# A change to a kernel

A Trainium2 kernel in raw Bass. Each change is traced through the code before it is run; then its result is given, and at the end why.

## The inputs

From the reference program:

~~~python
D_MODEL = 1024
BATCH = 1
SEQ = 1024
DEPTH = 2
N_HEADS_A = 8
HEAD_DIM_A = 64
ROPE_DIM_A = HEAD_DIM_A // 4
DILATED_BRANCHES = ((128, 1), (512, 4), (2048, 16))
MLA_HEADS = 8
MLA_NOPE = 64
MLA_ROPE = 32
MLA_V = 64
MLA_Q_RANK = 256
MLA_KV_RANK = 128
ROPE_THETA = 500000.0
Q_BLOCK = 128
MIX_A = N_HEADS_A * HEAD_DIM_A
MIX_B = MLA_HEADS * MLA_V
ATTN_IN = 3 * MIX_A + MLA_Q_RANK + MLA_KV_RANK + MLA_ROPE
D_INNER = 2 * D_MODEL
SSD_HEADDIM = 64
SSD_HEADS = D_INNER // SSD_HEADDIM
SSD_GROUPS = 4
D_STATE = 128
D_CONV = 4
CHUNK = 256
XBC_DIM = D_INNER + 2 * SSD_GROUPS * D_STATE
SSD_IN = D_INNER + XBC_DIM + SSD_HEADS
N_GROUPS = 4
EXPERTS_PER_GROUP = 8
N_EXPERTS = N_GROUPS * EXPERTS_PER_GROUP
TOP_K_IN_GROUP = 2
D_EXPERT = 512
MOE_BLOCK = 128
NORM_EPS = 1e-6
kernel_name = 'hybrid_dilated_mla_ssd_hmoe'
~~~

The reference program's inputs, by name, type and shape:

~~~text
x: float32 [1, 1024, 1024]
positions: int32 [1, 1024]
attn_norm: float32 [1, 1024]
w_in_attn: float32 [1, 1024, 1952]
mla_q_norm: float32 [1, 256]
w_uq: float32 [1, 256, 768]
mla_kv_norm: float32 [1, 128]
w_ukv: float32 [1, 128, 1024]
w_out_attn: float32 [1, 1024, 1024]
ssd_norm: float32 [1, 1024]
w_in_ssd: float32 [1, 1024, 5152]
conv_w: float32 [1, 4, 3072]
conv_b: float32 [1, 3072]
dt_bias: float32 [1, 32]
a_log: float32 [1, 32]
d_skip: float32 [1, 32]
gate_norm: float32 [1, 2048]
w_out_ssd: float32 [1, 2048, 1024]
moe_norm: float32 [2, 1024]
w_group: float32 [2, 1024, 4]
b_group: float32 [2, 4]
w_router: float32 [2, 1024, 32]
b_router: float32 [2, 32]
w_gate: float32 [2, 32, 1024, 512]
w_up: float32 [2, 32, 1024, 512]
w_down: float32 [2, 32, 512, 1024]
final_norm: float32 [1024]
~~~

## The kernel

This version passes the check below. Parts that the changes do not touch are left out, as marked.

~~~python
import math
from contextlib import ExitStack
import numpy as np
import concourse.bass as bass
from concourse import mybir
F32 = mybir.dt.float32
I32 = mybir.dt.int32
F32R = mybir.dt.float32r
ALU = mybir.AluOpType
ACT = mybir.ActivationFunctionType
AX = mybir.AxisListType
P = 128
D = 1024
S = 1024
NT = S // P
# ... lines 16 to 34 left out
NBLK = NE + 2 * S // P
# ... lines 36 to 50 left out
NFREQ = ROPE_A + ROPE_B
C_ID = 0
C_FREQ = C_ID + P
C_EARLY = C_FREQ + NFREQ
C_MASKA = C_EARLY
C_MASKB = C_MASKA + S
C_UPPER = C_MASKB + S
C_STRICT = C_UPPER + P
C_ONES = C_STRICT + P
C_IOTA = C_ONES + P
C_TOK = C_IOTA + P
C_DESC = C_TOK + 2 * NT
C_GDESC = C_DESC + EPG
C_BLK = C_GDESC + NG
NC_ = C_BLK + (NBLK - NE)
def constants():
    c = np.zeros((P, NC_), np.float32)
    c[:, C_ID:C_ID + P] = np.eye(P)
    q = np.arange(P)[:, None]
    dist = q + (S - P) - np.arange(S)[None, :]
    many = sum(((dist >= 0) & (dist <= w) & (dist % d == 0)).astype(np.float64) for w, d in BRANCHES)
    c[:, C_MASKA:C_MASKA + S] = np.where(many > 0, -np.log(np.maximum(many, 1)), -NEG)
    c[:, C_MASKB:C_MASKB + S] = np.where(dist >= 0, 0.0, -NEG)
    i = np.arange(P)[None, :]
    c[:, C_UPPER:C_UPPER + P] = q <= i
    c[:, C_STRICT:C_STRICT + P] = q < i
    c[:, C_ONES:C_ONES + P] = 1.0
    c[:, C_IOTA:C_IOTA + P] = i
    c[:, C_TOK:C_TOK + 2 * NT] = q + P * np.arange(2 * NT)[None, :] - NO_ROW
    def frequencies(rot):
        return (np.float32(THETA) ** (-np.arange(0, rot, 2, dtype=np.float32) / np.float32(rot))).astype(np.float32)
    c[:, C_FREQ:C_FREQ + NFREQ] = np.concatenate([s * frequencies(rot) for rot in (ROPE_A, ROPE_B) for s in (-1, 1)])
    c[:, C_DESC:C_DESC + EPG] = EPG - np.arange(EPG)
    c[:, C_GDESC:C_GDESC + NG] = NG - np.arange(NG)
    c[:, C_BLK:C_BLK + NBLK - NE] = np.arange(NBLK - NE)
    return c
PRIMED = 4
class Stage:
    spent = []
    def __init__(self, nc, name):
        self.nc, self.name, self.ctx, self.sems = nc, name, ExitStack(), []
    def __enter__(self):
        return self
    def sb(self, name, shape, dt=F32):
        return self.ctx.enter_context(self.nc.sbuf_tensor(f"{self.name}_{name}", shape, dt))
    def ps(self, name, shape, dt=F32):
        return self.ctx.enter_context(self.nc.psum_tensor(f"{self.name}_{name}", shape, dt))
    def sem(self, name):
        s = self.nc.alloc_semaphore(f"{self.name}_{name}")
        self.sems.append(s)
        return s
    def block(self, clear=True):
# ... lines 103 to 109 stand in the diff
            Stage.spent = Stage.spent + self.sems
class Names:
    pass
def bits(x):
    return x.bitcast(F32)
def split_product(nc, out, left, right, start, stop):
    (lh, ll), (rh, rl) = left, right
    nc.tensor.matmul(out, lh, rh, start=start, stop=False)
    nc.tensor.matmul(out, lh, rl, start=False, stop=False)
    return nc.tensor.matmul(out, ll, rh, start=False, stop=stop)
def keep_busy(nc, K, out, n):
    for _ in range(n):
        nc.tensor.transpose(out, K.ident, K.ident)
class Chain:
    def __init__(self, eng, sem, base=0):
        self.eng, self.sem, self.base, self.n = eng, sem, base, 0
    def __call__(self, ins):
        self.n += 1
        ins.then_inc(self.sem, 1)
        self.eng.wait_ge(self.sem, self.base + self.n)
LOW = QR + KVR + ROPE_B
BLOCKS = ((0, MIX_A), (MIX_A, MIX_A), (3 * MIX_A, LOW), (2 * MIX_A, MIX_A))
Q_BLK, K_BLK, L_BLK, V_BLK = range(4)
def project_stage(nc, K, A, F):
    UNITS = [(b, t) for b in range(len(BLOCKS)) for t in range(NT)]
    NU, NQK = len(UNITS), 2 * NT
    NW = ND * len(BLOCKS)
    RAW, RING, TOK, BANKS = 6, 9, 3, 3
    with Stage(nc, "proj") as st:
        HH, HL = (st.sb(n, [P, ND, S], F32R) for n in ("x_high", "x_low"))
        raw = [K.gain[:, j * HALF:(j + 1) * HALF] for j in range(2)] + [st.sb(f"raw{j}", [P, HALF]) for j in range(2, RAW)]
        wh, wl = ([st.sb(f"{n}{j}", [P, HALF], F32R) for j in range(RING)] for n in ("w_high", "w_low"))
        tok = [st.sb(f"tok{j}", [P, HA, DH]) for j in range(TOK)]
        cols = [st.sb(f"cols{a}", [P, HA // 2, P]) for a in range(2)]
        pos, posf = st.sb("pos", [NT, P], I32), st.sb("posf", [NT, P])
        ss, rstd = st.sb("ss", [P, NT]), st.sb("rstd", [P, NT])
        ss2, rstd2 = st.sb("ss2", [P, 2, NT]), st.sb("rstd2", [P, 2, NT])
        ta, tb = st.sb("rope_a", [P, HA, ROPE_A]), st.sb("rope_b", [P, HA, ROPE_A])
        kb = st.sb("rope_kb", [P, NT, ROPE_B])
        gains = st.sb("gain_rows", [2 * ND, P])
        junk2 = st.sb("junk2", [P, QR + KVR])
        ka = junk2[:, 0:NT * ROPE_B].rearrange("p (t n) -> p t n", n=ROPE_B)
        flat = F.low[:, :, :].rearrange("p t n -> p (t n)")
        junk, spare = flat[:, 2 * D:3 * D], st.sb("spare", [P, 1])
        ang, turns = (x[:, 0:NT * NFREQ].rearrange("p (t n) -> p t n", n=NFREQ) for x in (tok[1][:, :, :].rearrange("p h n -> p (h n)"), tok[2][:, :, :].rearrange("p h n -> p (h n)")))
        pm = [st.ps(f"pm{j}", [P, HALF]) for j in range(BANKS)]
        px = [st.ps(f"px{h}", [P, ND // 2, P]) for h in range(2)]
        pt = [st.ps(f"pt{a}", [P, HA // 2, P]) for a in range(2)]
        pp = st.ps("pp", [P, 4, P])
        consts_in, vecs_in, pos_in, rest_in, gains_out = (st.sem(n) for n in ("consts_in", "vecs_in", "pos_in", "rest_in", "gains_out"))
        x_loaded = [st.sem(f"x_loaded{t}") for t in range(NT)]
        raw_loaded = [st.sem(f"raw_loaded{j}") for j in range(RAW)]
        stored = [st.sem(f"stored{a}") for a in range(2)]
        pos_cast, pos_turned, angle, sine, gains_turned, gains_kept = (st.sem(n) for n in (
            "pos_cast", "pos_turned", "angle", "sine", "gains_turned", "gains_kept"))
        one, squares, mean, root, inverse, x_turned, x_high, x_low = (st.sem(n) for n in (
            "one", "squares", "mean", "root", "inverse", "x_turned", "x_high_ready", "x_low_ready"))
# ... lines 167 to 196 left out
        def _(sp):
# ... lines 198 to 205 left out
            def store(i):
# ... lines 207 to 209 left out
                sp.dma_start(dst[:, :, tile(t)], cols[i % 2][:, :, :]).then_inc(stored[i % 2], 16)
# ... lines 211 to 236 left out
            for a in range(2):
                sp.wait_ge(stored[a], 16 * (NQK // 2))
# ... lines 239 to 289 left out
        def _(act):
# ... lines 291 to 300 left out
            def take_root(t):
                act.wait_ge(mean, t + 1)
                nc.scalar.activation(rstd[:, t:t + 1], ss[:, t:t + 1], ACT.Sqrt).then_inc(root, 1)
# ... lines 304 to 327 left out
            nc.scalar.activation(spare[:, :], spare[:, :], ACT.Sqrt)
# ... lines 329 to 353 left out
        def _(dve):
# ... lines 355 to 360 left out
            def square(t):
# ... lines 362 to 366 left out
                V.tensor_scalar(ss[:, t:t + 1], ss[:, t:t + 1], 1.0 / D, EPS, ALU.mult, ALU.add).then_inc(mean, 1)
            def invert(t):
                dve.wait_ge(root, t + 1)
# ... lines 370 to 409 left out
            def keep(i):
                dve.wait_ge(turned, i + 1)
                if i >= 2:
                    dve.wait_ge(stored[i % 2], 16 * (i // 2))
# ... lines 414 to 442 left out
            V.memset(spare[:, :], 1.0).then_inc(one, 1)
# ... lines 444 to 617 left out
def attention_stage(nc, K, early_dma):
    PAIRS = (HA + HB) // 2
    STEPS = [(p, t) for p in range(PAIRS) for t in range(NT)]
    NS, RING, BANKS, EARLY = len(STEPS), 4, 2, HALF // P
    with Stage(nc, "att") as st:
        qk = [st.sb(f"qk{a}", [P, 4, S]) for a in range(2)]
        pr = [st.sb(f"pr{n}", [P, S]) for n in range(RING)]
# ... lines 625 to 627 left out
        sc = [st.ps(f"sc{a}", [P, S]) for a in range(2)]
# ... lines 629 to 737 left out
        def _(dve):
            def mask(s, a):
# ... lines 740 to 747 left out
                nc.vector.tensor_tensor_reduce(pr[n % RING][:, 0:w], sc[a][:, 0:w], m[:, S - w:S], 1.0, -NEG, ALU.add, ALU.min,
# ... lines 749 to 811 left out
def out_stage(nc, K, A):
    with Stage(nc, "out") as st:
        wh, wl = (st.sb(n, [P, ND, D], F32R) for n in ("w_high", "w_low"))
        oh, ol = ([st.sb(f"{n}{a}", [P, ND, P], F32R) for a in range(2)] for n in ("o_high", "o_low"))
        py = [st.ps(f"py{a}", [P, D]) for a in range(2)]
        junk, spare = st.sb("junk", [P, D]), st.sb("spare", [P, 1])
# ... lines 818 to 821 left out
        mean, root, rstd_ok = (st.sem(n) for n in ("mean", "root", "rstd_ready"))
# ... lines 823 to 848 left out
        def _(act):
# ... lines 850 to 858 left out
            nc.scalar.activation(spare[:, :], K.ones[:, 0:1], ACT.Sqrt)
# ... lines 860 to 866 left out
            act.wait_ge(mean, 1)
            nc.scalar.activation(K.rstd[:, 0:NT - 1], K.rstd[:, 0:NT - 1], ACT.Sqrt).then_inc(root, 1)
            square(NT - 1)
        @block.vector
        def _(dve):
# ... lines 872 to 882 left out
            for t in range(NT):
# ... lines 884 to 888 left out
                if t == NT - 2:
                    dve.wait_ge(squares, NT - 1)
                    V.tensor_scalar(K.rstd[:, 0:NT - 1], K.ssq[:, 0:NT - 1], 1.0 / D, EPS, ALU.mult, ALU.add).then_inc(mean, 1)
                    dve.wait_ge(root, 1)
                    V.reciprocal(K.rstd[:, 0:NT - 1], K.rstd[:, 0:NT - 1]).then_inc(rstd_ok, 1)
                    dve.wait_ge(rstd_ok, 1)
# ... lines 895 to 899 left out
def attention_layer(nc, K, A):
    with Stage(nc, "attn_layer") as outer:
        ctx, K.wo_loaded = outer.ctx, outer.sem("wo_loaded")
        def sb(name, shape):
            return ctx.enter_context(nc.sbuf_tensor(name, shape, F32))
        K.first, K.first_in = [K.gain[:, n * HALF:(n + 1) * HALF] for n in range(2)], outer.sem("first_in")
        K.kr_stored = outer.sem("shared_stored")
        K.q_stored, K.k_stored = ([outer.sem(f"{n}_stored{a}") for a in range(2)] for n in "qk")
        with ExitStack() as early:
            def tmp(name, shape, dt=F32):
                return early.enter_context(nc.sbuf_tensor(name, shape, dt))
# ... lines 911 to 916 left out
        K.B2, K.B1 = (sb(n, [P, ND, S]) for n in ("B2", "B1"))
        K.B3 = K.X
# ... lines 919 to 924 left out
def ssd_project_stage(nc, K, A):
# ... lines 926 to 928 left out
    NTILES, RAW, PAR, BANKS, RING = len(TILES), 3, range(2), 4, 3
# ... lines 930 to 952 left out
    with Stage(nc, "sproj") as st:
        raw = [K.gain[:, :], st.sb("raw1", [P, D]), K.pre[:, 4 * S + 2 * (LEFT + S):5 * S + 2 * (LEFT + S)]]
        with ExitStack() as early:
            hn = [early.enter_context(nc.sbuf_tensor(f"sproj_hn{a}", [P, D], F32))[:, :] for a in PAR]
# ... lines 957 to 961 left out
        acc, c, u = ([K.pre[:, first + a * w:first + (a + 1) * w] for a in PAR] for first, w in ((0, S), (2 * S, S), (4 * S, LEFT + S)))
# ... lines 963 to 968 left out
        ss, rstd, spare = st.sb("ss", [P, NT]), st.sb("rstd", [P, NT]), st.sb("spare", [P, 1])
# ... lines 970 to 985 left out
        squares, mean, root, inverted, scaled, x_turned, x_high, x_low, gained = (st.sem(n) for n in (
            "squares", "mean", "root", "inverted", "scaled", "x_turned", "x_high", "x_low", "gained"))
# ... lines 988 to 1011 left out
        def _(sp):
# ... lines 1013 to 1016 left out
            def rows_of(t):
                for k in PAR:
                    if t >= RING:
                        sp.wait_ge(added[k], t - RING + 1)
                    r = k * S + t * P
# ... lines 1022 to 1119 left out
        def _(act):
# ... lines 1121 to 1161 left out
            def take_root(t):
                act.wait_ge(mean, t + 1)
                nc.scalar.activation(ss[:, t:t + 1], ss[:, t:t + 1], ACT.Sqrt).then_inc(root, 1)
# ... lines 1165 to 1172 left out
            nc.scalar.activation(spare[:, :], K.ones[:, 0:1], ACT.Sqrt)
# ... lines 1174 to 1242 left out
        def _(dve):
# ... lines 1244 to 1265 left out
            def convolve(i):
# ... lines 1267 to 1272 left out
                V.tensor_scalar(acc[a][:, :], u[a][:, 0:S], tap[:, t, 0:1], None, ALU.mult).then_inc(steps, 1)
                for n in range(1, CONV):
                    dve.wait_ge(steps, (CONV - 1) * i + n)
                    last = V.scalar_tensor_tensor(out=acc[a][:, :], in0=u[a][:, n:n + S], scalar=tap[:, t, n:n + 1], in1=acc[a][:, :],
# ... lines 1277 to 1319 left out
            def average(t):
                dve.wait_ge(squares, t + 1)
                V.tensor_scalar(ss[:, t:t + 1], ss[:, t:t + 1], 1.0 / D, EPS, ALU.mult, ALU.add).then_inc(mean, 1)
            def invert(t):
                dve.wait_ge(root, t + 1)
# ... lines 1325 to 1391 left out
def scan_stage(nc, K, A, early_dma):
    GW, KT = HG * HD, HG * HD // P
    ITEMS = [(g, c) for g in range(G) for c in range(NT)]
    NI, RING, LOAD = len(ITEMS), 4, 4
    with Stage(nc, "scan") as st:
# ... lines 1397 to 1408 left out
        px, py = ([st.ps(f"{n}{a}", [P, GW]) for a in PAR] for n in ("px", "py"))
# ... lines 1410 to 1472 left out
        def _(pe):
# ... lines 1474 to 1487 left out
            def back(n):
# ... lines 1489 to 1513 left out
            for n in range(NI):
                if n + 1 < NI:
                    front(n + 1)
                back(n)
# ... lines 1518 to 1558 left out
        def _(dve):
# ... lines 1560 to 1580 left out
            def back(n):
# ... lines 1582 to 1604 left out
            for n in range(NI):
                if n + 1 < NI:
                    front(n + 1)
                back(n)
# ... lines 1609 to 1638 left out
def ssd_out_stage(nc, K, A):
# ... lines 1640 to 1642 left out
    with Stage(nc, "sout") as st:
# ... lines 1644 to 1648 left out
        py = [st.ps(f"py{a}", [P, D]) for a in range(2)]
        junk = st.sb("junk", [P, D])
        mean, root, rstd_ok, scaled, turned, high_ok, low_ok, w_high, w_low, done, added, squares, gain_in = (st.sem(n) for n in (
            "mean", "root", "rstd_ready", "scaled", "turned", "high_ready", "low_ready", "w_high_ready", "w_low_ready",
# ... lines 1653 to 1667 left out
        def _(act):
# ... lines 1669 to 1674 left out
            act.wait_ge(mean, 1)
            nc.scalar.activation(K.ss[:, :, :], K.ss[:, :, :], ACT.Sqrt).then_inc(root, 1)
# ... lines 1677 to 1695 left out
            act.wait_ge(mean, 2)
            nc.scalar.activation(K.rstd[:, 0:NT - 1], K.rstd[:, 0:NT - 1], ACT.Sqrt).then_inc(root, 1)
            square(ITEMS - 1)
        @block.vector
        def _(dve):
# ... lines 1701 to 1712 left out
            V.tensor_scalar(K.ss[:, :, :], K.ss[:, :, :], 1.0 / (DI // G), EPS, ALU.mult, ALU.add).then_inc(mean, 1)
            dve.wait_ge(root, 1)
            V.reciprocal(K.ss[:, :, :], K.ss[:, :, :]).then_inc(rstd_ok, 1)
            dve.wait_ge(rstd_ok, 1)
# ... lines 1717 to 1737 left out
            V.tensor_scalar(K.rstd[:, 0:NT - 1], K.ssq[:, 0:NT - 1], 1.0 / D, EPS, ALU.mult, ALU.add).then_inc(mean, 1)
            dve.wait_ge(root, 2)
            V.reciprocal(K.rstd[:, 0:NT - 1], K.rstd[:, 0:NT - 1]).then_inc(rstd_ok, 1)
            dve.wait_ge(rstd_ok, 2)
# ... lines 1742 to 1778 left out
def ssd_layer(nc, K, A):
    with Stage(nc, "ssd_layer") as outer:
        ctx, K.wo_loaded = outer.ctx, outer.sem("wo_loaded")
        def sb(name, shape):
            return ctx.enter_context(nc.sbuf_tensor(name, shape, F32))
        K.heads, K.ss = sb("heads", [P, 7, NT, HS]), sb("gate_ss", [P, NT, G])
        W = HG * HALF
        X = HG * HD // P * HALF
        K.pre = sb("pre", [P, W + X + 2 * (HALF + CONV - 1)])
        K.sums = K.pre[:, 0:W].rearrange("p (h n) -> p h n", n=HALF)
        K.xT = K.pre[:, W:W + X].rearrange("p (k n) -> p k n", n=HALF)
        K.bT, K.cT = (K.pre[:, W + X + n * HALF:W + X + (n + 1) * HALF] for n in range(2))
        K.first_loaded, K.first_sums = outer.sem("first_loaded"), outer.sem("first_sums")
        def first_operands(sp):
            sp.dma_start(K.bT, K.XC[DI // P, :, 0:HALF]).then_inc(K.first_loaded, 16)
            sp.dma_start(K.cT, K.XC[DI // P + G, :, 0:HALF]).then_inc(K.first_loaded, 16)
            sp.dma_start(K.xT, K.XC[0:HG * HD // P, :, 0:HALF].rearrange("k p n -> p k n")).then_inc(K.first_loaded, 16)
            sp.dma_start(K.sums, K.CSR[0:HG, 0:HALF].partition_broadcast(P)).then_inc(K.first_sums, 16)
        K.first_operands = first_operands
        with ExitStack() as early:
            K.HH, K.HL = (early.enter_context(nc.sbuf_tensor(f"ssd_{n}", [P, ND, S], F32R)) for n in ("high", "low"))
            ssd_project_stage(nc, K, A)
        K.w_out = sb("w_out", [P, DI // P // 2, D])
        K.y_first = [sb(f"y_first{a}", [P, G // 2, DI // G]) for a in range(2)]
        K.y_loaded = [outer.sem(f"y_loaded{a}") for a in range(2)]
        def out_weights(sp, k):
            if k < DI // P // 2:
                sp.dma_start(K.w_out[:, k, :], A["w_out_ssd"][k * P:(k + 1) * P, :]).then_inc(K.wo_loaded, 16)
        scan_stage(nc, K, A, out_weights)
        ssd_out_stage(nc, K, A)
def plan_stage(nc, K, A, layer, M, first_weights):
    C, T2, RING, CH = K.consts, 2 * NT, 4, 2 * P
    PACK = 4096
    HALVES = P // 2 + NL
    with Stage(nc, f"plan{layer}") as st:
        wr = st.sb("wr", [P, ND, NL])
        rstd = K.rstd
        gf = K.gain
        hn = K.hn_first + [st.sb(f"hn{a}", [P, D])[:, :] for a in range(2, RING)]
        hT = [st.sb(f"hT{a}", [P, ND, CH]) for a in range(2)]
        lt, fold = st.sb("lt", [HALVES, S]), st.sb("fold", [HALVES, NL])
        L = st.sb("L", [P, NT, NL])
        gm, gv, m1, m2, ex, den, gden = (st.sb(n, [P, NT]) for n in ("gm", "gv", "m1", "m2", "ex", "den", "gden"))
        eden = [st.sb(f"eden{k}", [P, NT]) for k in range(2)]
        goh, gt = st.sb("goh", [P, NT, NG]), st.sb("gt", [P, NT, NG])
        pick = st.sb("pick", [P, NT, EPG, NG])
        ing, et = st.sb("ing", [P, NT, EPG]), st.sb("et", [P, NT, EPG])
        oh = [st.sb(f"oh{k}", [P, NT, EPG]) for k in range(2)]
        either = st.sb("either", [P, NT, EPG])
        choice = st.sb("choice", [P, 2, NT, NE])
        both = st.sb("both", [P, NT, NE])
        before = st.sb("before", [P, NT, NE])
        cum = st.sb("cum", [P, NT, NE])
        prod = st.sb("prod", [P, 2, NT, NE])
        count, more, diag = (st.sb(n, [P, NE]) for n in ("count", "more", "diag"))
        mine = st.sb("mine", [P, 1])
        rank, extra, where, expert, start, first = (st.sb(n, [P, T2]) for n in ("rank", "extra", "where", "expert", "start", "first"))
        planf = st.sb("planf", [P, 1 + NE])
        row1, col1 = st.sb("row1", [P, T2, P]), st.sb("col1", [P, T2, NBLK])
        second = st.sb("second", [P, NBLK])
        tp = [st.ps(f"tp{a}", [P, ND, P]) for a in range(2)]
        lg = [st.ps(f"lg{a}", [P, HALF]) for a in range(2)]
# ... lines 1841 to 1848 stand in the diff
            "chain", "exp_in", "exp_done", "chosen", "counted", "mine_ready", "firsts", "one_hot", "placed", "cleared"))
        stored = [st.sem(f"stored{a}") for a in range(RING)]
        block = st.block()
        @block.sync
        def _(sp):
            for j in range(2):
                sp.dma_start(wr[:, j * (ND // 2):(j + 1) * (ND // 2), :],
                             A["w_route"][layer].rearrange("(k p j) n -> j p k n", p=P, j=2)[j]).then_inc(wr_loaded, 16)
            for s in M.primed:
                sp.sem_inc(s, PRIMED)
            for t in range(NT):
                if t >= 2:
                    sp.wait_ge(rows, t - 1)
                sp.dma_start(K.HN[t * P:(t + 1) * P, :], hn[t % RING]).then_inc(stored[t % RING], 16)
            first_weights(sp)
            for a in range(RING):
                sp.wait_ge(stored[a], 16 * (NT // RING))
        @block.gpsimd
        def _(pool):
            nc.gpsimd.memset(lt[P // 4:P // 2, :], 0.0).then_inc(lt_clear, 1)
            pool.wait_ge(lt_clear, 1)
# ... lines 1870 to 1875 stand in the diff
                if t >= 2:
                    pe.wait_ge(rows, t - 1)
                    pe.wait_ge(kept, t - 1)
                for j in range(ND):
                    last = nc.tensor.transpose(tp[t % 2][:, j, :], hn[t % RING][:, j * P:(j + 1) * P], K.ident)
                last.then_inc(turned, 1)
            def logits_of(j):
                pe.wait_ge(kept, 2 * j + 2)
                if j >= 2:
                    pe.wait_ge(lt_ok, j - 1)
                for k in range(ND):
                    first = k % 2 * P // 2
                    last = nc.tensor.matmul(lg[j % 2][first:first + NL, 0:CH], wr[:, k, :], hT[j % 2][:, k, :], start=(k < 2), stop=(k >= ND - 2))
                last.then_inc(by_expert, 1)
            def keep_busy(n):
                for _ in range(n):
                    nc.tensor.matmul(tp[0][:, 0:4, :], K.ident, C[:, C_UPPER:C_UPPER + HALF], start=True, stop=True)
            def turn_back(j):
                pe.wait_ge(lt_ok, j + 1)
                for t in (2 * j, 2 * j + 1):
                    last = nc.tensor.matmul(plogits[:, t, :], lt[:, t * P:(t + 1) * P], fold[:, :], start=True, stop=True)
                last.then_inc(logits, 1)
            turn(0)
            turn(1)
            pe.wait_ge(wr_loaded, 32)
            pe.wait_ge(fold_ok, 1)
            for j in range(NT // 2):
                if j + 1 < NT // 2:
                    turn(2 * j + 2)
                    turn(2 * j + 3)
                logits_of(j)
                if j:
                    turn_back(j - 1)
            turn_back(NT // 2 - 1)
            keep_busy(6)
            pe.wait_ge(chosen, 1)
            nc.tensor.matmul(pcum[:, 1, :, :], K.ones, both[:, :, :], start=True, stop=True)
            nc.tensor.matmul(pcum[:, 0, :, :], K.strict, both[:, :, :], start=True, stop=True).then_inc(counted, 1)
            keep_busy(2)
            pe.wait_ge(mine_ok, 1)
            nc.tensor.matmul(pfirst, mine[:, 0:1].to_broadcast([P, P]), K.strict[:, 0:NE], start=True, stop=True).then_inc(firsts, 1)
            keep_busy(8)
            for n in range(T2):
                if n % NT == 0:
                    pe.wait_ge(onehot, n // NT + 1)
                last = nc.tensor.matmul(ptab, row1[:, n, :], col1[:, n, :], start=(n == 0), stop=(n == T2 - 1))
            last.then_inc(placed, 1)
        @block.scalar
        def _(act):
            act.wait_ge(mean, 1)
            nc.scalar.activation(rstd[:, NT - 1:], rstd[:, NT - 1:], ACT.Sqrt).then_inc(root, 1)
            def keep_logits(j):
                act.wait_ge(by_expert, j + 1)
                act.wait_ge(lt_clear, 1)
# ... lines 1930 to 1946 left out
        def _(dve):
            step = Chain(dve, chain)
            V = nc.vector
            def over(x, shape, axis):
                return x.unsqueeze(axis).to_broadcast(shape)
# ... lines 1952 to 1964 left out
            V.tensor_scalar(rstd[:, NT - 1:], K.ssq[:, NT - 1:], 1.0 / D, EPS, ALU.mult, ALU.add).then_inc(mean, 1)
            V.tensor_tensor(fold[:, :], K.ident[0:HALVES, 0:NL], K.ident[0:HALVES, P // 2:P // 2 + NL], ALU.add).then_inc(fold_ok, 1)
            for t in range(2, NT):
                if t == NT - 1:
                    dve.wait_ge(root, 1)
                    V.reciprocal(rstd[:, t:], rstd[:, t:]).then_inc(rstd_ok, 1)
                    dve.wait_ge(rstd_ok, 1)
                if t >= RING:
                    dve.wait_ge(turned, t - RING + 1)
                    dve.wait_ge(stored[t % RING], 16 * (t // RING))
# ... lines 1975 to 1991 left out
            V.tensor_tensor(both[:, :, :].rearrange("p t (g e) -> p t g e", g=NG), *chosen_of(either), ALU.mult).then_inc(chosen, 1)
            V.tensor_tensor(ex[:, :], m2[:, :], m1[:, :], ALU.subtract).then_inc(expin, 1)
            for k in range(2):
                step(V.tensor_tensor(choice[:, k, :, :].rearrange("p t (g e) -> p t g e", g=NG), *chosen_of(oh[k]), ALU.mult))
            for k in range(2):
                step(V.scalar_tensor_tensor(out=expert[:, k * NT:(k + 1) * NT], in0=gden[:, :], scalar=-float(EPG), in1=eden[k][:, :],
                                            op0=ALU.mult, op1=ALU.subtract))
            step(V.tensor_scalar(expert[:, :], expert[:, :], float(NG * EPG + EPG), None, ALU.add))
            dve.wait_ge(counted, 1)
            step(V.tensor_reduce(count[:, :], pcum[:, 1, :, :].rearrange("p t e -> p e t"), AX.X, ALU.add))
            step(V.tensor_scalar(more[:, :], count[:, :], -1.0, 0.0, ALU.add, ALU.max))
            whole(more[:, :], more[:, :], P)
            V.tensor_tensor_reduce(diag[:, :], more[:, :], K.ident[:, 0:NE], 1.0, 0.0, ALU.mult, ALU.add, mine[:, :]).then_inc(mine_ok, 1)
            step(V.memset(before[:, 0, :], 0.0))
            for t in range(NT - 1):
                step(V.tensor_tensor(before[:, t + 1, :], before[:, t, :], pcum[:, 1, t, :], ALU.add))
            step(V.tensor_tensor(cum[:, :, :], before[:, :, :], pcum[:, 0, :, :], ALU.add))
            dve.wait_ge(firsts, 1)
            step(V.scalar_tensor_tensor(out=cum[:, :, :], in0=over(pfirst, [P, NT, NE], 1), scalar=float(PACK), in1=cum[:, :, :],
                                        op0=ALU.mult, op1=ALU.add))
            for k in range(2):
                step(V.tensor_tensor(prod[:, k, :, :], choice[:, k, :, :], cum[:, :, :], ALU.mult))
            step(V.tensor_reduce(rank[:, :], prod[:, :, :, :].rearrange("p k t e -> p (k t) e"), AX.X, ALU.add))
            for part, unit in ((first, PACK), (extra, P)):
                whole(part[:, :], rank[:, :], unit)
                step(V.scalar_tensor_tensor(out=rank[:, :], in0=part[:, :], scalar=-float(unit), in1=rank[:, :], op0=ALU.mult, op1=ALU.add))
            step(V.tensor_tensor(start[:, :], first[:, :], extra[:, :], ALU.add))
            step(V.scalar_tensor_tensor(out=start[:, :], in0=start[:, :], scalar=float(NE - 1), in1=expert[:, :], op0=ALU.add, op1=ALU.subtract))
            step(V.tensor_scalar(extra[:, :], extra[:, :], 0.0, None, ALU.is_gt))
            step(V.tensor_tensor(start[:, :], start[:, :], extra[:, :], ALU.mult))
            step(V.tensor_tensor(where[:, :], expert[:, :], start[:, :], ALU.add))
            for h in range(2):
                part = slice(h * NT, (h + 1) * NT)
                shape = [P, NT, NBLK]
                V.tensor_tensor(row1[:, part, :], over(C[:, C_IOTA:C_IOTA + P], [P, NT, P], 1), over(rank[:, part], [P, NT, P], 2), ALU.is_equal)
                step(V.tensor_tensor(col1[:, part, :], over(C[:, C_IOTA:C_IOTA + NBLK], shape, 1), over(where[:, part], shape, 2), ALU.is_equal))
                V.tensor_tensor(col1[:, part, :], col1[:, part, :], over(C[:, C_TOK + h * NT:C_TOK + (h + 1) * NT], shape, 2),
                                ALU.mult).then_inc(onehot, 1)
            dve.wait_ge(expd, 2)
            step(V.tensor_reduce(gv[:, :], gt[:, :, :], AX.X, ALU.add))
            step(V.tensor_scalar(den[:, :], ex[:, :], 1.0, None, ALU.add))
            step(V.tensor_tensor(den[:, :], den[:, :], gv[:, :], ALU.mult))
            step(V.reciprocal(K.weight[:, 0, :], den[:, :]))
            step(V.tensor_tensor(K.weight[:, 1, :], K.weight[:, 0, :], ex[:, :], ALU.mult))
            step(V.memset(M.tokens[:, NBLK:], NO_ROW))
            step(V.tensor_tensor(M.upto[:, :], pfirst, more[:, :], ALU.add))
            step(V.tensor_copy(planf[:, 1:1 + NE], C[:, C_IOTA:C_IOTA + NE]))
            step(V.tensor_scalar(planf[:, 0:1], M.upto[:, NE - 1:NE], 1.0, None, ALU.add))
            whole(planf[:, 0:1], planf[:, 0:1], 2)
            step(V.tensor_scalar(planf[:, 0:1], planf[:, 0:1], float(NE // 2 - 1), None, ALU.add))
            step(V.tensor_copy(M.plan[:, 0:1 + NE], planf[:, :]))
# ... lines 2043 to 2049 stand in the diff
    FK = DE // P
    PIECES, AHEAD = 12, 3
    HALF_K = ND // 2
    with Stage(nc, f"moe{layer}") as st:
        wh, wl = ([st.sb(f"{n}{j}", [P, PIECE], F32R) for j in range(SPLIT_SLOTS)] for n in ("w_high", "w_low"))
        pick, back = ([st.sb(f"{n}{a}", [P, 1], I32) for a in range(2)] for n in ("pick", "back"))
        spare, unused = st.sb("spare", [P, 4], I32), st.sb("unused", [P, 4], I32)
        xg, gathered = M.xg, M.gathered
        xh, xl = ([st.sb(f"{n}{a}", [P, ND, P], F32R) for a in range(2)] for n in ("x_high", "x_low"))
        sg, hid = st.sb("sg", [P, DE]), st.sb("hid", [P, DE])
        owner = hid[:, :].rearrange("p (b e) -> p b e", e=NE)
        ownerf = sg[:, 0:NBLK - NE]
        hh, hl = ([st.sb(f"{n}{a}", [P, FK, P], F32R) for a in range(2)] for n in ("h_high", "h_low"))
        y = [st.sb(f"y{a}", [P, D]) for a in range(2)]
        pg, pu = st.ps("pg", [P, DE]), st.ps("pu", [P, DE])
        px, ph = st.ps("px", [P, FK, P]), st.ps("ph", [P, FK, P])
        py = [st.ps(f"py{a}", [P, D]) for a in range(2)]
        w_high, w_low, w_used, x_turned, x_high, x_low = M.w_high, M.w_low, M.w_used, M.x_turned, M.x_high, M.x_low
        h_turned, h_high, h_low, silu_done, hid_ok, y_kept = M.h_turned, M.h_high, M.h_low, M.silu_done, M.hid_ok, M.y_kept
        stored = [st.sem(f"stored{a}") for a in range(2)]
        picked, ready = M.picked, M.ready
        cleared, owners, planned = (st.sem(n) for n in ("cleared", "owners", "planned"))
        block = st.block(clear=False)
        def rounds_less_one(eng):
            return eng.value_load(M.plan[0:1, 0:1], min_val=NE // 2 - 1, max_val=NBLK // 2 - 1)
        def turned_first(a):
            return py[a][:, :].rearrange("p (k n) -> p k n", n=P)
        def ahead(i, c):
            return (i, c + AHEAD) if c + AHEAD < PIECES else (i + 1, c + AHEAD - PIECES)
        @block.sync
        def _(sp):
            n = rounds_less_one(sp)
            sp.wait_ge(planned, 1)
            def expert(b):
                return sp.value_load(M.plan[0:1, bass.ds(b + 1, 1)], min_val=0, max_val=NE - 1)
            def load(i, c, e):
                j = c % RAW_SLOTS
                sp.wait_ge(w_low, i * PIECES + (c - RAW_SLOTS + 1) + PRIMED)
                sp.dma_start(M.place(c), M.piece(c, e)).then_inc(M.raw_loaded[j], 16)
            with sp.Fori(0, n) as i:
                e = [expert(i * 2), expert(i * 2 + 1)]
                for c in range(RAW_SLOTS, PIECES):
                    load(i, c, e[BLOCK_OF[c]])
                e = [expert(i * 2 + 2), expert(i * 2 + 3)]
                for c in range(RAW_SLOTS):
                    load(i + 1, c, e[BLOCK_OF[c]])
            e = [expert(n * 2), expert(n * 2 + 1)]
            for c in range(RAW_SLOTS, PIECES):
                load(n, c, e[BLOCK_OF[c]])
            if layer:
                sp.dma_start(K.gain[:, :], A["final_norm"].partition_broadcast(P)).then_inc(K.final_in, 16)
            for a in range(2):
                sp.wait_ge(stored[a], n * 16 + 32)
            for k in range(2):
                sp.dma_start(K.y_rows[k], Y[k * S:k * S + P, :]).then_inc(K.y_in[k], 16)
        @block.gpsimd
        def _(pool):
            n = rounds_less_one(pool)
            def gather(b, a, done):
                nc.gpsimd.tensor_copy(pick[a][:, :], M.tokens[:, bass.ds(b, 1)]).then_inc(picked[a], 1)
                pool.wait_ge(picked[a], done + 1 + PRIMED)
                nc.gpsimd.tensor_tensor(spare[:, a:a + 1], pick[a][:, :], pick[a][:, :], ALU.add)
                nc.gpsimd.indirect_dma_start(out=xg[a][:, :], out_offset=None, in_=K.HN[:, :],
                                             in_offset=bass.IndirectOffsetOnAxis(ap=pick[a][:, :], axis=0),
                                             bounds_check=S - 1, oob_is_err=False).then_inc(gathered[a], 16)
            def scatter(i, a):
                pool.wait_ge(stored[a], i * 16 + 16)
                nc.gpsimd.tensor_copy(back[a][:, :], M.rows[:, bass.ds(i * 2 + a, 1)]).then_inc(ready[a], 1)
                pool.wait_ge(ready[a], i + 1 + PRIMED)
                pool.wait_ge(y_kept, i * 2 + a + 1 + PRIMED)
# ... lines 2120 to 2129 stand in the diff
                pool.dma_start(K.unused[a * P:(a + 1) * P, :], unused[:, :]).then_inc(stored[a], 16)
            for a in range(2):
                pool.wait_ge(gathered[a], 16)
                pool.wait_ge(x_turned, 2 * (a + 1) + PRIMED)
                gather(2 + a, a, 0)
            with pool.Fori(0, n) as i:
                for a in range(2):
                    pool.wait_ge(gathered[a], i * 16 + 32)
                    pool.wait_ge(x_turned, i * 4 + (4 + 2 * (a + 1)) + PRIMED)
                    gather(i * 2 + (4 + a), a, i + 1)
                for a in range(2):
                    scatter(i, a)
# ... lines 2142 to 2147 stand in the diff
            n = rounds_less_one(pe)
            def turn_x(i, a, half):
                seq = 2 * a + half
                pe.wait_ge(gathered[a], i * 16 + 16)
                pe.wait_ge(x_low, i * 4 + seq + PRIMED)
                for j in range(FK):
                    c = (half * FK + j) * P
                    last = nc.tensor.transpose(px[:, j, :], xg[a][:, c:c + P], K.ident)
                last.then_inc(x_turned, 1)
            def first(i, c, a, out, half):
                j = c % SPLIT_SLOTS
                h, l = (w[j][:, :].rearrange("p (k n) -> p k n", n=DE) for w in (wh, wl))
                pe.wait_ge(w_low, i * PIECES + c + 1 + PRIMED)
                for k in range(HALF_K):
                    kk = half * HALF_K + k
                    x = k % 2 * (ND // 2) + kk // 2
                    last = split_product(nc, out[:, :], (xh[a][:, x, :], xl[a][:, x, :]), (h[:, k, :], l[:, k, :]), kk == 0, kk == ND - 1)
                last.then_inc(w_used, 1)
            def down(i, c, a, half):
                j = c % SPLIT_SLOTS
                h, l = (w[j][:, :].rearrange("p (k n) -> p k n", n=D) for w in (wh, wl))
                pe.wait_ge(w_low, i * PIECES + c + 1 + PRIMED)
                for k in range(FK // 2):
                    kk = half * (FK // 2) + k
                    for cols in (slice(0, HALF), slice(HALF, D)):
                        last = split_product(nc, py[a][:, cols], (hh[a][:, kk, :], hl[a][:, kk, :]), (h[:, k, cols], l[:, k, cols]),
                                             kk == 0, kk == FK - 1)
                last.then_inc(w_used, 1)
            def turn_h(i, a):
                pe.wait_ge(hid_ok, i * 2 + a + 1 + PRIMED)
                pe.wait_ge(h_low, i * 2 + a + PRIMED)
                for j in range(FK):
                    last = nc.tensor.transpose(ph[:, j, :], hid[:, j * P:(j + 1) * P], K.ident)
                last.then_inc(h_turned, 1)
            def round_(i, more):
                pe.wait_ge(x_low, i * 4 + 2 + PRIMED)
                pe.wait_ge(silu_done, i * 2 + PRIMED)
                first(i, 0, 0, pg, 0)
                first(i, 1, 0, pg, 1)
                pe.wait_ge(hid_ok, i * 2 + PRIMED)
                first(i, 2, 0, pu, 0)
                first(i, 3, 0, pu, 1)
                if more:
                    turn_x(i + 1, 0, 0)
                pe.wait_ge(x_low, i * 4 + 4 + PRIMED)
                pe.wait_ge(silu_done, i * 2 + 1 + PRIMED)
                first(i, 4, 1, pg, 0)
                first(i, 5, 1, pg, 1)
                turn_h(i, 0)
                if more:
                    turn_x(i + 1, 0, 1)
                pe.wait_ge(hid_ok, i * 2 + 1 + PRIMED)
# ... lines 2200 to 2214 left out
            for a in range(2):
                pe.wait_ge(gathered[a], 16)
                for j in range(ND):
                    last = nc.tensor.transpose(turned_first(a)[:, j, :], xg[a][:, j * P:(j + 1) * P], K.ident)
# ... lines 2219 to 2223 left out
            for a in range(2):
                pe.wait_ge(stored[a], n * 16 + 32)
        @block.scalar
        def _(act):
# ... lines 2228 to 2245 left out
            def keep_y(i, a):
                act.wait_ge(w_used, i * PIECES + (2 * a + 10) + PRIMED)
                act.wait_ge(stored[a], i * 16 + 16)
# ... lines 2249 to 2288 left out
        def _(dve):
# ... lines 2290 to 2336 left out
            V.tensor_tensor(owner, M.upto[:, :].unsqueeze(1).to_broadcast(shape),
                            C[:, C_BLK:C_BLK + NBLK - NE].unsqueeze(2).to_broadcast(shape), ALU.is_le).then_inc(owners, 1)
            dve.wait_ge(owners, 1)
            V.tensor_reduce(ownerf, owner, AX.X, ALU.add).then_inc(owners, 1)
            dve.wait_ge(owners, 2)
            V.tensor_scalar(ownerf, ownerf, float(NE - 1), None, ALU.min).then_inc(owners, 1)
            dve.wait_ge(owners, 3)
            V.tensor_copy(M.plan[:, 1 + NE:], ownerf).then_inc(planned, 1)
# ... lines 2345 to 2352 left out
def combine_stage(nc, K, name, final=None):
    RING, OUT = 4, 4
    with Stage(nc, name) as st:
        rows = [[K.y_rows[k]] + [st.sb(f"rows{k}{a}", [P, D])[:, :] for a in range(1, RING)] for k in range(2)]
        junk, spare = st.sb("junk", [P, D]), st.sb("spare", [P, 1])
# ... lines 2358 to 2364 left out
        squares, mean, root, inverted, scaled, turned, kept, high_ok, lowered = (st.sem(n) for n in (
            "squares", "mean", "root", "inverted", "scaled", "turned", "kept", "high_ready", "lowered"))
        stored = [st.sem(f"stored{a}") for a in range(OUT)]
# ... lines 2368 to 2371 left out
        def _(sp):
            for t in range(1, NT):
                for k in range(2):
                    if t >= RING:
                        sp.wait_ge(added[k], t - RING + 1)
                    r = k * S + t * P
                    sp.dma_start(rows[k][t % RING], K.Y[r:r + P, :]).then_inc(got[k][t % RING], 16)
        @block.vector
        def _(dve):
# ... lines 2381 to 2390 left out
            def average(t):
                dve.wait_ge(squares, t + 1)
                V.tensor_scalar(ss[:, t:t + 1], ss[:, t:t + 1], 1.0 / D, EPS, ALU.mult, ALU.add).then_inc(mean, 1)
            def invert(t):
                dve.wait_ge(root, t + 1)
                V.reciprocal(rstd[:, t:t + 1], ss[:, t:t + 1]).then_inc(inverted, 1)
            def finish(t):
                if final is not None:
# ... lines 2399 to 2401 left out
                    if t >= OUT:
                        dve.wait_ge(stored[t % OUT], 16 * (t // OUT))
# ... lines 2404 to 2424 left out
        def _(act):
# ... lines 2426 to 2430 left out
            def take_root(t):
                act.wait_ge(mean, t + 1)
                nc.scalar.activation(ss[:, t:t + 1], ss[:, t:t + 1], ACT.Sqrt).then_inc(root, 1)
# ... lines 2434 to 2441 left out
            def store(t):
                for n, cols in enumerate(parts(t)):
                    act.wait_ge(scaled, t + 1 + n)
                    act.dma_start(K.out[t * P:(t + 1) * P, cols], hn[t % OUT][:, cols]).then_inc(stored[t % OUT], 16)
            nc.scalar.activation(spare[:, :], K.ones[:, 0:1], ACT.Sqrt)
# ... lines 2447 to 2459 left out
            if final is not None:
                for a in range(OUT):
                    act.wait_ge(stored[a], 16 * (NT // OUT + (a == OUT - 1)))
# ... lines 2463 to 2482 left out
def moe_layer(nc, K, A, layer):
    M = Names()
    with Stage(nc, f"moes{layer}") as st:
        M.raw = [st.sb(f"raw{j}", [P, PIECE]) for j in range(RAW_SLOTS)]
        M.raw_loaded = [st.sem(f"raw_loaded{j}") for j in range(RAW_SLOTS)]
        M.plan, M.upto = st.sb("plan", [P, 1 + NBLK], I32), st.sb("upto", [P, NE])
        M.tokens, M.rows = st.sb("tokens", [P, NBLK + 4], I32), st.sb("rows", [P, NBLK], I32)
        source = {kind: A[f"w_{kind}"][layer].rearrange("e (k p j) n -> e p k (j n)", p=P, j=2) for kind in ("gate", "up")}
        source['down'] = A["w_down"][layer].rearrange("e (k p) n -> e p k n", p=P)
        def piece(c, e):
            w = source[KIND_OF[c]]
            k = w.shape[2] // 2
            return w[bass.ds(e, 1), :, c % 2 * k:(c % 2 + 1) * k, :].rearrange("a p k n -> p (a k) n")
        def place(c):
            return M.raw[c % RAW_SLOTS][:, :].rearrange("p (k n) -> p k n", n=D)
        M.piece, M.place = piece, place
# ... lines 2499 to 2501 left out
        M.xg = [st.sb(f"xg{a}", [P, D]) for a in range(2)]
        M.gathered = [st.sem(f"gathered{a}") for a in range(2)]
        M.w_high, M.w_low, M.w_used = (st.sem(n) for n in ("w_high_ready", "w_low_ready", "w_used"))
        M.x_turned, M.x_high, M.x_low = (st.sem(n) for n in ("x_turned", "x_high_ready", "x_low_ready"))
        M.h_turned, M.h_high, M.h_low = (st.sem(n) for n in ("h_turned", "h_high_ready", "h_low_ready"))
        M.silu_done, M.hid_ok, M.y_kept = (st.sem(n) for n in ("silu_done", "hidden", "y_kept"))
        M.picked, M.ready = ([st.sem(f"{n}{a}") for a in range(2)] for n in ("picked", "back_ready"))
        M.primed = [M.w_high, M.w_low, M.w_used, M.x_turned, M.x_high, M.x_low, M.h_turned, M.h_high, M.h_low,
                    M.silu_done, M.hid_ok, M.y_kept, *M.picked, *M.ready]
        plan_stage(nc, K, A, layer, M, first_weights)
        expert_stage(nc, K, A, layer, M)
def program(nc, A, out):
    K = Names()
    Stage.spent = []
    K.out = out
    K.QA = nc.dram_tensor("QA", (HA, DH, S), F32).ap()
    K.KA = nc.dram_tensor("KA", (HA, DH, S), F32).ap()
    K.QB = nc.dram_tensor("QB_", (HB, KB, S), F32).ap()
    K.KB = nc.dram_tensor("KB_", (HB, KB, S), F32).ap()
    K.HN = nc.dram_tensor("HN", (S, D), F32).ap()
    K.Z, K.YS = (nc.dram_tensor(n, (S, DI), F32).ap() for n in ("Z", "YS"))
    K.XC = nc.dram_tensor("XC", (XBC // P, P, S), F32).ap()
    K.CSR = nc.dram_tensor("CSR", (HS, S), F32).ap()
    K.G = nc.dram_tensor("G", (2, D), F32).ap()
    K.unused = nc.dram_tensor("unused", (2 * P, 4), I32).ap()
    K.Y = nc.dram_tensor("Y", (2 * S, D), F32).ap()
    with ExitStack() as ctx:
        def sb(name, shape):
            return ctx.enter_context(nc.sbuf_tensor(name, shape, F32))
        K.X, K.consts, K.vecs = sb("X", [P, NT, D]), sb("consts", [P, NC_]), sb("vecs", [P, NV])
        K.gain = sb("gain", [P, D])
        K.ssq, K.weight = sb("ssq", [P, NT]), sb("weight", [P, 2, NT])
        c = K.consts
        K.ident = c[:, C_ID:C_ID + P]
        K.maskA, K.maskB = c[:, C_MASKA:C_MASKA + S], c[:, C_MASKB:C_MASKB + S]
        K.y_rows = K.hn_first = [K.maskA, K.maskB]
        K.rstd = sb("rstd", [P, NT])
        whole = ctx.enter_context(Stage(nc, "whole"))
        K.y_in, K.final_in = [whole.sem(f"y_in{k}") for k in range(2)], whole.sem("final_in")
        K.upper, K.strict, K.ones = (c[:, n:n + P] for n in (C_UPPER, C_STRICT, C_ONES))
# ... lines 2542 to 2548 left out
def arrange(inputs):
# ... lines 2550 to 2560 left out
    conv = np.concatenate([a["conv_w"][0], a["conv_b"][0][None]], axis=0)
    wr = np.concatenate([a["w_group"], a["w_router"]], axis=2)
    out = {
        "consts": constants(), "vecs": np.concatenate(vecs, axis=1),
        "x": a["x"].reshape(S, D), "positions": a["positions"].reshape(S),
        "w_in_attn": a["w_in_attn"][0],
        "w_uq": np.concatenate([uq[:, :, NOPE:], uq[:, :, :NOPE]], axis=2).reshape(QR, HB * KB),
# ... lines 2568 to 2574 left out
def declare(nc, arrays):
    A = {n: nc.dram_tensor(f"in_{n}", v.shape, mybir.dt.from_np(v.dtype), kind="ExternalInput").ap() for n, v in arrays.items()}
    out = nc.dram_tensor("out", (S, D), F32, kind="ExternalOutput").ap()
    program(nc, A, out)
def kernel(**inputs):
# ... lines 2580 to 2585 left out
    return r.results[0]["out"].reshape(1, S, D)
~~~

## The check

Each version is built for the chip and then run in the instruction-level simulator with its race detector on. The run must end, and the outputs must be finite and agree with the reference within bounds. A version can fail by a data race, a semaphore race, a deadlock, NaN or inf, wrong values, a read of memory that it has not written, or a refusal by the build. The simulator fills memory that was never written with NaN and refuses most reads of bytes that still belong to an earlier tile. The race detector takes semaphore waits and drains, with what follows from them, as order. Queue order serves between TensorE's matmuls and transposes, except in the row-tile case below; on another engine it does not order a compute instruction's write after an earlier compute instruction's read, whatever the distance. It also counts as data races, when nothing orders them, two engines on one PSUM bank and 32-partition quadrant, reads included; two matmuls from different row tiles of one tiling mode into one bank and quadrant; and two Pool instructions in which different Q7 cores both read or both write the same 16 partitions, the cores being counted from each operand's start partition. A wait on an engine's compute instruction covers its earlier compute instructions. Most reads of SBUF or PSUM bytes last written under another tensor's name are refused, padding included.

## Change 1, to the kernel above

~~~diff
--- before.py
+++ after.py
@@ -103,7 +103,7 @@
         if clear and Stage.spent:
             self.nc.clear_and_free_semaphores(Stage.spent)
             Stage.spent = []
-        return self.ctx.enter_context(self.nc.Block())
+        return self.ctx.enter_context(self.nc.Block(no_gpsimd_drain=True))
     def __exit__(self, kind, *rest):
         self.ctx.close()
         if kind is None:
@@ -1841,8 +1841,8 @@
         plg, pcum = st.ps("plg", [P, HALF]), st.ps("pcum", [P, 2, NT, NE])
         plogits = plg[:, 0:NT * NL].rearrange("p (t n) -> p t n", n=NL)
         ptab, pfirst = lg[0][:, 0:NBLK], lg[1][:, 0:NE]
-        wr_loaded, fold_ok, lt_clear, mean, root, rstd_ok = (st.sem(n) for n in (
-            "wr_loaded", "fold_ready", "logits_cleared", "mean", "root", "rstd_ok"))
+        wr_loaded, fold_ok, lt_clear, mean, root, rstd_ok, tokens_ok = (st.sem(n) for n in (
+            "wr_loaded", "fold_ready", "logits_cleared", "mean", "root", "rstd_ok", "tokens_ready"))
         rows, turned, kept, by_expert, lt_ok, logits = (st.sem(n) for n in (
             "rows", "turned", "kept", "by_expert", "logits_kept", "logits"))
         chain, expin, expd, chosen, counted, mine_ok, firsts, onehot, placed, cleared = (st.sem(n) for n in (
@@ -1870,6 +1870,13 @@
             for a in range(2):
                 nc.gpsimd.memset(M.xg[a][:, :], 0.0).then_inc(cleared, 1)
             pool.wait_ge(cleared, 2)
+            for a in range(RING):
+                pool.wait_ge(stored[a], 16 * (NT // RING))
+            pool.wait_ge(tokens_ok, 1)
+            for a in range(2):
+                nc.gpsimd.indirect_dma_start(out=M.xg[a][:, :], out_offset=None, in_=K.HN[:, :],
+                                             in_offset=bass.IndirectOffsetOnAxis(ap=M.tokens[:, a:a + 1], axis=0),
+                                             bounds_check=S - 1, oob_is_err=False).then_inc(M.gathered[a], 16)
         @block.tensor
         def _(pe):
             def turn(t):
@@ -2043,7 +2050,7 @@
             dve.wait_ge(placed, 1)
             step(V.tensor_scalar(second[:, :], ptab, float(S - NO_ROW), -float(S), ALU.is_ge, ALU.mult))
             V.scalar_tensor_tensor(out=M.tokens[:, 0:NBLK], in0=ptab, scalar=float(NO_ROW), in1=second[:, :], op0=ALU.add,
-                                   op1=ALU.add)
+                                   op1=ALU.add).then_inc(tokens_ok, 1)
             step(V.tensor_scalar(M.rows[:, :], ptab, float(NO_ROW), None, ALU.add))
 def expert_stage(nc, K, A, layer, M):
     Y = K.Y
@@ -2120,10 +2127,6 @@
                 nc.gpsimd.tensor_tensor(spare[:, 2 + a:3 + a], back[a][:, :], back[a][:, :], ALU.add)
                 nc.gpsimd.indirect_dma_start(out=Y[:, :], out_offset=bass.IndirectOffsetOnAxis(ap=back[a][:, :], axis=0),
                                              in_=y[a][:, :], in_offset=None, bounds_check=2 * S - 1, oob_is_err=False).then_inc(stored[a], 16)
-            for a in range(2):
-                nc.gpsimd.indirect_dma_start(out=xg[a][:, :], out_offset=None, in_=K.HN[:, :],
-                                             in_offset=bass.IndirectOffsetOnAxis(ap=M.tokens[:, a:a + 1], axis=0),
-                                             bounds_check=S - 1, oob_is_err=False).then_inc(gathered[a], 16)
             nc.gpsimd.memset(unused[:, :], 0).then_inc(cleared, 1)
             pool.wait_ge(cleared, 1)
             for a in range(2):
@@ -2142,6 +2145,8 @@
             for a in range(2):
                 scatter(n, a)
                 pool.wait_ge(gathered[a], n * 16 + 32)
+            for a in range(2):
+                pool.wait_ge(stored[a], n * 16 + 32)
             pool.nop()
         @block.tensor
         def _(pe):
~~~

### Trace

1. The hunks in order.
   - `Stage.block` now opens every Block with `no_gpsimd_drain=True`.
   - `plan_stage` gets semaphore `tokens_ok`.
   - The plan Pool body gains waits on `stored[0..3]` and `tokens_ok`, plus two indirect gathers from `K.HN` into `M.xg[a]`, each adding 16 to `M.gathered[a]`.
   - The DVE write of `M.tokens[:, 0:NBLK]` gains `.then_inc(tokens_ok, 1)`.
   - The expert Pool body loses its two opening gathers.
   - The expert Pool body gains final waits `stored[a] >= n * 16 + 32`.

2. Names. The tuple gains `tokens_ok` and the string list gains `"tokens_ready"`: seven targets, seven names. `stored` and `RING = 4` are defined before `st.block()`. `M.xg`, `M.gathered` and `M.tokens` are made in `moe_layer` before `plan_stage` is called, and `K.HN` is made in `program`. One more semaphore is small against the 256 on the core, of which some are reserved; the full total depends on omitted lines.

3. Does the gather read complete rows of `K.HN`? Sync stores tile t with `.then_inc(stored[t % RING], 16)` for t = 0..7. `stored[0]` is raised by t = 0 and 4, `stored[1]` by 1 and 5, `stored[2]` by 2 and 6, `stored[3]` by 3 and 7. Each ends at 32. Pool waits for `16 * (8 // 4)` = 32 on all four. A DMA's full increment means its data has landed, as the Trainium skill states under "DMA: Bandwidth & Descriptors". A value of 32 is the maximum on each semaphore, so partial increments of the two stores cannot imitate it. All 1024 rows are therefore in place.

4. Are the offsets ready? The gather reads columns 0 and 1 of `M.tokens`. They are written by `V.scalar_tensor_tensor(out=M.tokens[:, 0:NBLK], ...)`, which now raises `tokens_ok` on its own completion, and Pool waits for 1. The earlier memset covers only `M.tokens[:, NBLK:]` and is stepped. The next DVE instruction writes `M.rows`, a different tensor. No later printed instruction writes `M.tokens`, so the in-flight offset read has no writer against it.

5. Is the destination safe? `nc.gpsimd.memset(M.xg[a][:, :], 0.0).then_inc(cleared, 1)` runs for both buffers, then `pool.wait_ge(cleared, 2)` precedes the gathers. Rows skipped by `bounds_check=S - 1, oob_is_err=False` keep zero rather than NaN. The operands have the same form as in the removed block: I32 offsets of one column, SBUF destination, Pool queue. There is no PSUM operand.

6. Can the new Pool waits close a cycle? `stored` depends on Sync, which waits on `rows`. `tokens_ok` depends on DVE, which waits on `placed` from PE. Both early Pool signals, `lt_clear` and the two `cleared` increments, are issued ahead of the new waits. The ACT wait `act.wait_ge(lt_clear, 1)` is met early. Nothing printed in the plan waits for the new gathers, so no cycle appears.

7. The gathers may still be in flight when the plan block ends without a Pool drain. Which bytes do they hold? `M.xg` and `M.tokens` belong to `moes{layer}`, which encloses both stages; `K.HN` is DRAM. The plan's own tensors, whose space is reused by the expert weights, are not touched. `stored` and `tokens_ok` are already met when the gathers are issued. The only semaphore in flight is `M.gathered`, which enters `Stage.spent` only when the outer stage closes. Further, the expert block is `st.block(clear=False)`, so nothing is cleared there.

8. The first expert consumers. PE does `pe.wait_ge(gathered[a], 16)` before transposing `xg[a]`. Pool does `pool.wait_ge(gathered[a], 16)` and `pool.wait_ge(x_turned, 2 * (a + 1) + PRIMED)` before `gather(2 + a, a, 0)`. Thus the second increment cannot begin until the first is complete and the reader is finished. The removed block carried no wait; the following `memset(unused)` keeps its own `cleared` wait.

9. Counts of `gathered[a]` over the stage: 16 from the plan, 32 after `gather(2 + a, a, 0)`, then 16 for each of n trips, with `gather(..., i + 1)`. Trip 0 waits for 32; a middle trip i = 5 waits for 112; the last, i = n-1, waits for 16n + 16. The final wait is 16n + 32, equal to the total. No gather is left in flight when its semaphore is later cleared or `K.HN` is rewritten.

10. Counts of `stored[a]` in the expert: the `unused` DMA gives 16, scatters for rounds 0..n-1 give 16n, and `scatter(n, a)` gives 16. The total is 16n + 32, exactly the new wait. With the drain gone, this wait keeps Pool from leaving with scatters outstanding. Sync and PE wait for the same value, and nothing increments after it, so it can be met in only one way.

11. Do Pool compute instructions now escape past a block's end? The plan memsets are waited through `lt_clear` and `cleared`. In the expert, `tensor_copy` into `pick` and `back` is waited through `picked` and `ready`. The last `nc.gpsimd.tensor_tensor(spare[:, 2 + a:3 + a], ...)` has no increment of its own. After it come a Pool DMA with `stored[a]`, the final waits and `pool.nop()`. For a = 0, the later `ready[1]` wait covers it as an earlier Pool instruction. For a = 1, only the DMA's completion follows. If the block end left out every Pool completion, that write of `spare` could meet the combine stage's reuse of the space. The printed lines do not show what the block's closing barrier retains, and the Trainium skill does not say. This place stays open as a residual risk.

12. Other stages also lose the drain. Their Pool bodies are mostly left out, so nothing is decided about them. The printed `clear_and_free_semaphores(Stage.spent)` meets only semaphores whose visible Pool DMAs have been waited to full value.

13. Weighing. Order, counts, lifetimes and initial contents of the moved gather close. The riskiest new access is the indirect read of `K.HN` that crosses the block boundary into `M.xg`; it is closed by the four `stored` waits, `tokens_ok`, and `pe.wait_ge(gathered[a], 16)`. If a failure appears, it should be a data race from unwaited Pool work such as the last `spare` write. The forecast is a pass.

Verdict before the run: it passes the check (chance of passing: 70 in 100).

### Result

The version failed with a data race.

~~~text
RaceCondition: Single-core race (core 0)
WRITE(sproj_gate_high0) without proper synchronization with prior op READ(moe0_back1) which is Pool instruction #204, but this WRITE is only synchronized with Pool instructions through #203.
Prior Instruction I-8046 :  PL TensorTensor wait:S[moes0_y_kept]>=R[Pool_tmp_8043] out=[dt.int32@moe0_spare_set+3:[[4, 128], [1, 1]]] in=[dt.int32@moe0_back1_set:[[1, 128], [1, 1]], dt.int32@moe0_back1_set:[[1, 128], [1, 1]]] op=AluOpType.add 
Current Instruction I-11481 : ACT Activation wait:S[sproj_raw_loaded0]>=16 out=[dt.float32r@sproj_gate_high0_set:[[1024, 128], [1, 512]]] in=[dt.float32@gain_set:[[1024, 128], [1, 512]], 0, dt.float32@vecs_set+24:[[219, 128], [1, 1]], 0] func=ActivationFunctionType.Copy 
~~~

## Trying a fix

Step 11 left this place open. Pool instruction #204, the `spare` add for a = 1, reads `moe0_back1`; `ACT` writes `sproj_gate_high0` knowing Pool only through #203. One later Pool instruction, awaited after both final scatters, can supply its completion; `cleared` can carry that.

~~~diff
--- before.py
+++ after.py
@@ -2148,4 +2148,6 @@
             for a in range(2):
                 pool.wait_ge(stored[a], n * 16 + 32)
+            nc.gpsimd.memset(unused[:, :], 0).then_inc(cleared, 1)
+            pool.wait_ge(cleared, 2)
             pool.nop()
         @block.tensor
~~~

The wait for 2 covers the closing `memset` and every earlier Pool instruction. Both DMAs that read `unused` have completed under the `stored` waits. The opening wait for 1 is ordered before the second increment. If left-out lines also raise `cleared`, the count of 2 would be wrong. An unawaited Pool instruction in a left-out body of the SSD stages could be a second fault; the first MoE layer being reached speaks against one earlier. A pass is likely. Chance of passing: 80 in 100.

The patched version passed the check.

The run confirms that an awaited closing Pool instruction ends the reported race; the patched version was not run on a chip. This cures the fault: `cleared` reaches 2 only after the closing `memset`, and that wait covers the `spare` add before it. The patch gives up no part of the change and costs one more Pool instruction and wait at the end of the body. The forecast's remarks on left-out lines were guesses, and no left-out Pool body was examined.

## Why change 1 failed

Without a drain, a Pool instruction's completion orders only what waits on its own semaphore or on that of a later Pool compute instruction, with what follows from such a wait; a DMA's completion reports that DMA's data. For the chip, the Trainium skill's page "GPSIMD Engine Reference" states that completion gates what waits on the instruction's semaphore; that a wait on a later instruction covers the earlier ones is the check's rule. Before the change, plain `self.nc.Block()` left the Pool drain at the block's end, which covered this instruction. Whether the race would do harm on a chip is unclear.

The trace in hindsight. Step 11 reached the exact instruction: "For a = 1, only the DMA's completion follows." It then left the place open, and step 13 forecast a pass. The diff itself prints `no_gpsimd_drain=True`, the `tensor_tensor` prints no `.then_inc`, and the following waits name only `gathered` and `stored`, both raised by DMAs. With the drain gone, no printed line orders that instruction, which should have decided the forecast as a race.

Step 13 ranked the moved gather as the riskiest access, yet its fallback guess, a data race from unwaited Pool work, was right. Step 11 looked to the `spare` write and to the combine stage, whereas the run reported the same instruction's read against a later stage. The counts in steps 3, 9 and 10 recount correctly.

To carry over. When a change removes the Pool drain at block ends, find the last Pool compute instruction of each body and check that its own increment, or a later Pool compute instruction's, is waited on, or that an explicit drain follows it, before another engine reuses its bytes. A wait on a DMA issued after it does not cover it.
